# A change to a kernel

A Trainium2 kernel in raw Bass. Each change is traced through the code before it is run; then its result is given, and at the end why.

## The inputs

From the reference program:

~~~python
D_MODEL = 1024
BATCH = 1
SEQ = 256
DEPTH = 2
HEAD_DIM = 64
BLOCK = 128
A_Q_HEADS = 8
A_KV_HEADS = 2
A_GROUP = A_Q_HEADS // A_KV_HEADS
A_WINDOW = 128
B_HEADS = 8
C_HEADS = 16
C_PATTERNS = ((128, 1), (512, 4), (2048, 16))
MEM_LEN = 256
X_HEADS = 4
X_HEAD_DIM = D_MODEL // X_HEADS
D_FF = 2816
RMS_EPS = 1e-6
A_Q_W = A_Q_HEADS * HEAD_DIM
A_KV_W = A_KV_HEADS * HEAD_DIM
B_W = B_HEADS * HEAD_DIM
EVEN_IN = A_Q_W + 2 * A_KV_W + 3 * B_W
EVEN_MIX = A_Q_W + B_W
ODD_IN = 3 * C_HEADS * HEAD_DIM
ODD_MIX = C_HEADS * HEAD_DIM
EPS = 1e-6
A_HEADS = 8
A_DHEAD = 64
A_QK = A_HEADS * 2 * A_DHEAD
A_V = A_HEADS * 2 * A_DHEAD
Q_BLOCK = 128
M_HEADS = 8
M_DQK = 64
M_DV = 128
M_QK = M_HEADS * M_DQK
M_V = M_HEADS * M_DV
CONV_K = 4
CHUNK = 64
F_BIAS_OFFSET = 3.0
FFN_SCALE = 0.5
SPLIT_SIZES = [A_QK, A_QK, A_V, M_QK, M_QK, M_V, M_V, M_HEADS, M_HEADS, 2 * D_MODEL]
SPLIT_IDX = [int(v) for v in np.cumsum(SPLIT_SIZES)[:-1]]
C_IN = int(sum(SPLIT_SIZES))
def setup_inputs(seed=0):
    out = dict(first_inputs(seed))
    for name, value in second_inputs(seed + 1).items():
        if name != "x":
            out[name + "_2"] = value
    return out
def setup_inputs(seed=0):
    import zlib
    import numpy as np
    out = dict(_drawn_inputs(seed))
    spreads = {}
    factors = {'ffn1_norm': 2.839,
     'ev_q_gain': 8.0,
     'ev_k_gain': 8.0,
     'od_q_gain': 8.0,
     'od_k_gain': 8.0,
     'xa_norm': 8.0,
     'xa_mem_norm': 7.409,
     'xa_q_gain': 8.0,
     'xa_k_gain': 8.0,
     'ffn2_norm': 3.619,
     'attn_lam_q1_2': 34.71,
     'conv_b_2': 32.739,
     'igate_b_2': 200.0,
     'gate_b_2': 64.0,
     'ffn2_norm_post_2': 19.989,
     'ev_sinks': 8.0,
     'ffn1_norm_pre_2': 8.0,
     'ffn1_norm_post_2': 8.0,
     'mix_norm_pre_2': 5.994,
     'attn_lam_q2_2': 7.668,
     'attn_lam_k2_2': 8.0,
     'attn_norm_w_2': 8.0,
     'fgate_b_2': 4.374,
     'mlstm_norm_w_2': 8.0,
     'mix_norm_post_2': 8.0,
     'ffn2_norm_pre_2': 5.098}
    for name, (base, spread) in spreads.items():
        noise = np.random.default_rng([zlib.crc32(name.encode()), seed]).standard_normal(out[name].shape)
        drawn = base * np.exp(spread * noise) if base else spread * noise
        out[name] = __import__('jax').numpy.asarray(drawn.astype(out[name].dtype))
    for name, factor in factors.items():
        out[name] = (out[name] * factor).astype(out[name].dtype)
    return out
~~~

## The kernel

This version passes the check below. Parts that the changes do not touch are left out, as marked.

~~~python
import math
from contextlib import ExitStack
import numpy as np
import concourse.bass as bass
from concourse import mybir
F32 = mybir.dt.float32
F32R = mybir.dt.float32r
ALU = mybir.AluOpType
ACT = mybir.ActivationFunctionType
AX = mybir.AxisListType
P = 128
D = 1024
T = 256
C = D // P
DFF = 2816
FJ = DFF // P
HD = 64
# ... lines 18 to 20 left out
RING = 6
AHEAD = 4
FFN_TILES = 3 * FJ
C_PATTERNS = ((128, 1), (512, 4), (2048, 16))
# ... lines 25 to 53 left out
def make_constants():
# ... lines 55 to 70 left out
    count = sum(((d >= 0) & (d % dil == 0) & (d // dil <= w // dil)).astype(np.int64) for w, dil in C_PATTERNS)
    log = np.log(np.maximum(count, 1)).astype(np.float32)
    biasc = [np.where(count > 0, -s * d.astype(np.float32) + log, np.float32(FAR)) for s in slopes(16)]
    both = [np.ascontiguousarray(np.concatenate(b, 1).astype(np.float32)) for b in (biasa, biasc)]
# ... lines 75 to 78 left out
    return con, both[0], both[1], heads
# ... lines 80 to 83 left out
class Tally:
    def __init__(self):
        self.count = {}
    def next(self, sem, k=1):
        self.count[sem] = self.count.get(sem, 0) + k
        return self.count[sem]
    def so_far(self, sem):
        return self.count.get(sem, 0)
def build(nc, stream_d, x_d, mem_d, vec_d, con_d, biasa_d, biasc_d, heads_d, out_d, stages=STAGES):
    total = sum(TILES[s] for s, _ in stages)
    with ExitStack() as ctx:
        def sb(name, shape, dt=F32):
            return ctx.enter_context(nc.sbuf_tensor(name, shape, dt))
        def sem(name):
            return ctx.enter_context(nc.semaphore(name))
        raw = sb("raw", [P, RAW, D])
        sb("gap_a", [P, 40])
        a_two = sb("a", [P, C, 2, T], F32R)
        sb("gap_b", [P, 64])
        b_two = sb("b", [P, C, 2, T], F32R)
        a_hi, a_lo = a_two[:, :, 0, :], a_two[:, :, 1, :]
        b_hi, b_lo = b_two[:, :, 0, :], b_two[:, :, 1, :]
# ... lines 106 to 114 left out
        pt = sb("pt", [P, 2, 2 * T])
# ... lines 116 to 118 left out
        sil = sb("sil", [P, 2, T])
        hmid = sb("hmid", [P, 2, T])
        sb("gap_w", [P, 12])
        w_hi = sb("w_hi", [P, RING, D], F32R)
        w_lo = sb("w_lo", [P, RING, D], F32R)
# ... lines 124 to 133 left out
        lam = sb("lam", [P, 8])
        lamt = sb("lamt", [P, HD])
        eps = sb("eps", [P, 7])
        one = sb("one", [P, 1])
        warmed = sb("warmed", [P, 1])
        n_consts = 8
        x_updates = C * len(stages)
        bank = [ctx.enter_context(nc.psum_tensor(f"bank{i}", [P, 512], F32)) for i in range(8)]
# ... lines 142 to 149 stand in the diff
        ident = con[:, CON["ident"]:CON["ident"] + P]
        after = con[:, CON["after"]:CON["after"] + P]
        strict = con[:, CON["strict"]:CON["strict"] + 384]
        future = con[:, CON["future"]:CON["future"] + 384]
        causal = con[:, CON["causal"]:CON["causal"] + 384]
        def gain(name, c=0):
            return vec[:, VEC[name] + c:VEC[name] + c + 1]
        def acc(c):
            return bank[c // 2][:, (c % 2) * T:(c % 2 + 1) * T]
# ... lines 159 to 165 stand in the diff
        norm_hi, norm_lo, mem_hi, mem_lo = sem("norm_hi"), sem("norm_lo"), sem("mem_hi"), sem("mem_lo")
        rcol_mm, rcol_ready = sem("rcol_mm"), sem("rcol_ready")
        w_evac, v_ready = sem("w_evac"), sem("v_ready")
        hsq, hss, hroot, hrecip, h_bc, qk_ready = (sem("hsq"), sem("hss"), sem("hroot"), sem("hrecip"), sem("h_bc"),
                                                   sem("qk_ready"))
        s_mm, max_done, exp_done, recip_done = sem("s_mm"), sem("max_done"), sem("exp_done"), sem("recip_done")
        p_ready, a_part, a_ready = sem("p_ready"), sem("a_part"), sem("a_ready")
        tr_done, pt_ready = sem("tr_done"), sem("pt_ready")
        o_done, o_hi, o_lo, o_out = sem("o_done"), sem("o_hi"), sem("o_lo"), sem("o_out")
        zb_mm, zb_ready, tb_ready, sp_ready = sem("zb_mm"), sem("zb_ready"), sem("tb_ready"), sem("sp_ready")
        af_mm, e_ready, ex_ready, ab_ready = sem("af_mm"), sem("e_ready"), sem("ex_ready"), sem("ab_ready")
        g_x, g_sp, g_rows, gcol_mm, gcol_ready = (sem("g_x"), sem("g_sp"), sem("g_rows"), sem("gcol_mm"),
                                                  sem("gcol_ready"))
        conv_ready, silu_qk = sem("conv_ready"), sem("silu_qk")
        mb_mm, st_mm, d_ready, wt_ready, eb_ready = (sem("mb_mm"), sem("st_mm"), sem("d_ready"), sem("wt_ready"),
                                                     sem("eb_ready"))
        pm_ready, nd_mm, hm_ready = sem("pm_ready"), sem("nd_mm"), sem("hm_ready")
        mo_ready, ym_ready, lam_sum, lam_exp = sem("mo_ready"), sem("ym_ready"), sem("lam_sum"), sem("lam_exp")
        sp_hi, sp_lo, gate_ready, mrg_ready = sem("sp_hi"), sem("sp_lo"), sem("gate_ready"), sem("mrg_ready")
        y_ready = sem("y_ready")
        gain_loaded, par_loaded, con_loaded = sem("gain_loaded"), sem("par_loaded"), sem("con_loaded")
        x_loaded = [sem(f"x_loaded{half}") for half in range(2)]
        mem_loaded, bias_loaded = sem("mem_loaded"), sem("bias_loaded")
        act_step, dve_step, pool_step, out_done = sem("act_step"), sem("dve_step"), sem("pool_step"), sem("out_done")
        def groups_of(kind):
            if kind == "even":
                return [dict(maps=[([t], [4], slice(HD * m, HD * m + HD), t + 4 * m) for m in range(2)],
                             outs=[(m, HD * m, HD, HD * m, 0) for m in range(2)], dst=[t]) for t in range(4)]
            if kind == "odd":
                return [dict(maps=[([t], [8 + t], slice(HD * m, HD * m + HD), 2 * t + m) for m in range(2)],
                             outs=[(m, P * t + HD * m, HD, HD * m, 0) for m in range(2)], dst=[t]) for t in range(8)]
            if kind == "xa":
                return [dict(maps=[([8 + 2 * h, 9 + 2 * h], [2 * h, 2 * h + 1], slice(0, P), None)],
                             outs=[(0, T * h + P * m, P, 0, T * m) for m in range(2)], dst=[2 * h, 2 * h + 1])
                        for h in range(4)]
            return [dict(maps=[([h], [8 + h], slice(HD * m, HD * m + HD), None) for m in range(2)],
                         outs=[(0, P * h, P, 0, 0)], dst=[h]) for h in range(8)]
        T_BANK, O_BANK = 4, 6
# ... lines 204 to 237 left out
        def before(kind, layer):
# ... lines 239 to 248 left out
            def vh(i, half):
                return ("vh", "a" if kind == "odd" or kind == "even" else "b", "x" if kind in ("odd", "even") else "m", v, i, half)
# ... lines 251 to 313 left out
        def hn_squares(name, g):
            if name in ("diff", "lstm"):
                return sq[:, 4 * (g % 2) + 2:4 * (g % 2) + 4, :]
            return (hmid, sil)[g % 2][:, :, :]
        blk = ctx.enter_context(nc.Block())
        @blk.sync
        def _(sp):
            def load(n, slot):
                sp.dma_start(raw[:, slot, :], stream_d[n]).then_inc(raw_loaded[slot], 16)
            for n in range(3):
                load(n, n)
            for half in range(2):
                part = slice(half * C // 2, (half + 1) * C // 2)
                sp.dma_start(x[:, part, :], x_d[:, part, :]).then_inc(x_loaded[half], 16)
# ... lines 328 to 341 left out
        def _(pe):
            t = Tally()
            at = [0]
            turn = [0]
            last_read = [None, None]
            qk_of = {}
            evac_of = {}
            v_of = {}
            v_out = [None]
            tail_out = {}
# ... lines 352 to 358 stand in the diff
            def wait_split(n):
                pe.wait_ge(hi_split, n + 1)
                pe.wait_ge(lo_split, n + 1)
            def w_tile(n, slot, out, hi, lo, ready=None):
                wait_split(n)
                for c in range(C):
                    if ready:
                        ready(c)
                    wh, wl = w_hi[:, slot, c * P:(c + 1) * P], w_lo[:, slot, c * P:(c + 1) * P]
                    mm(out, wh, hi[:, c, :], c == 0, False)
# ... lines 369 to 385 stand in the diff
                if last_read[k]:
                    pe.wait_ge(*last_read[k])
                last_read[k] = (read_by, t.next(read_by, count))
                return bank[W_BANKS[k]]
            def three(buf, tiles, where):
                k, n = turn[0] % 2, at[0]
                outs = [bank[i] for i in where or (W_BANKS[k], W_BANKS[1 - k], T_BANK)]
                hi, lo = act_of[buf]
                ready = fresh.pop(buf)
# ... lines 395 to 400 left out
                for c in range(C):
                    ready(c)
                    for i in range(3):
                        slot = (n + i) % RING
                        wh, wl = w_hi[:, slot, c * P:(c + 1) * P], w_lo[:, slot, c * P:(c + 1) * P]
                        mm(outs[i][:, 0:T], wh, hi[:, c, :], c == 0, False)
                        mm(outs[i][:, 0:T], wh, lo[:, c, :], False, False)
                        last = mm(outs[i][:, 0:T], wl, hi[:, c, :], False, c == C - 1)
                        if c == C - 1:
                            last.then_inc(tile_mm, 1)
                at[0] += 3
            def w_next(buf, read_by, where=None):
# ... lines 413 to 417 left out
                w_tile(at[0], at[0] % RING, out[:, 0:T], *act_of[buf], fresh.pop(buf, None))
                at[0] += 1
            def v_half(buf, half):
                if half == 0:
                    v_out[0] = w_bank(v_ready, 2)
                out = v_out[0]
                hi, lo = act_of[buf]
                assert buf not in fresh
                wait_split(at[0])
                slot = at[0] % RING
                for e in range(4):
                    c = 4 * half + e
                    wh, wl = w_hi[:, slot, e * T:(e + 1) * T], w_lo[:, slot, e * T:(e + 1) * T]
                    for b in range(2):
                        o, tok = out[:, b * T:(b + 1) * T], slice(b * P, b * P + P)
                        mm(o, hi[:, c, tok], wh, c == 0 and b == 0, False, True)
                        mm(o, lo[:, c, tok], wh, False, False, True)
                        last = mm(o, hi[:, c, tok], wl, False, c == C - 1, True)
                last.then_inc(tile_mm, 1)
# ... lines 437 to 458 left out
                return lambda c: pe.wait_ge(s, base + c + 1)
            def pairs(base):
                return lambda c: pe.wait_ge(sp_lo, base + c // 2 + 1) if c % 2 == 0 else None
            def once(s, value):
                return lambda c: pe.wait_ge(s, value) if c == 0 else None
            def ffn(k, after_mixer):
                base = k * FJ
# ... lines 466 to 488 stand in the diff
                    for c in range(C):
                        out = acc(c)
                        wh, wl = w_hi[:, slot, c * P:(c + 1) * P], w_lo[:, slot, c * P:(c + 1) * P]
                        mm(out, wh, h[0][:, jj, :], first and c % 2 == 0, False, True)
                        mm(out, wh, h[1][:, jj, :], False, False, True)
                        last = mm(out, wl, h[0][:, jj, :], False, final, True)
# ... lines 495 to 514 stand in the diff
                    down(n, n % RING, j % 2, base + j, final=j == FJ - 1)
                at[0] += FFN_TILES
                if k >= 4:
                    for c in range(C):
                        sum_chunk(c)
                t.next(x_ready, C)
            def unit(kind, *u):
                if kind == "w":
# ... lines 523 to 529 left out
                elif kind == "v":
                    for half in range(2):
                        v_half(u[0], half)
# ... lines 533 to 551 left out
            def head_sums(name, i, layer, a, b):
# ... lines 553 to 563 left out
                else:
                    tiles = range(1 if a == b else 2)
                    outs = [bank[STAT][64 * pair + 32 * e:64 * pair + 32 * e + 32, 0:T] for e in tiles]
                    for e in tiles:
                        last = mm(outs[e], mat, s[:, e, :], True, name != "lstm", True)
                    if name == "lstm":
                        for e in tiles:
                            last = mm(outs[e], mat, den2[:, 2 * i + e, :], False, True, True)
# ... lines 572 to 578 left out
            def head_spread(name, layer, group):
# ... lines 580 to 583 left out
                outs = [bank[k] for k in spread_banks(name, group[-1][0]) if k is not None]
                if len(outs) == 1:
# ... lines 586 to 590 left out
                    outs.append(bank[W_BANKS[k]])
                for p, (i, a, b) in enumerate(group):
                    qk_of[a] = qk_of[b] = t.next(qk_ready)
                    if p and len(outs) == 2:
                        pe.wait_ge(h_bc, t.so_far(h_bc))
                    for e in range(1 if a == b else 2):
                        part = slice(64 * p + 32 * e, 64 * p + 32 * e + 32)
                        out = outs[2 * p + e][:, 0:T] if len(outs) == 4 else outs[e][:, p * T:(p + 1) * T]
                        last = mm(out, spread[part, :], r[part, :], True, True)
# ... lines 600 to 603 left out
            def attention(kind, layer):
# ... lines 605 to 611 left out
                def scores(g):
# ... lines 613 to 621 left out
                    for b, (lo, hi) in enumerate(spans(kind)):
                        for e in range(len(maps[0][0])):
                            for m, (qs, ks, part, _) in enumerate(maps):
                                last = mm(bank[2 * (g % 2) + m][:, lo:hi], z[part, qs[e], b * P:(b + 1) * P],
                                          z[part, ks[e], 0:hi - lo], e == 0, e == len(qs) - 1)
                                if b == 1 and e == len(qs) - 1:
                                    last.then_inc(s_mm, 1)
                def values(g):
# ... lines 630 to 640 left out
                    outs = groups[g]["outs"]
                    order = [(kb, o) for o in outs for kb in range(2)] if kind == "xa" else [(kb, o) for kb in range(2) for o in outs]
                    for kb, (m, vc, width, row, col) in order:
                        p = pt[:, (n_sets * g + m) % 2, :]
# ... lines 645 to 666 left out
                def outputs(tile, c0, c1):
                    hi, lo = act_of["a" if kind == "xa" else "b"]
                    pe.wait_ge(o_lo, base[o_lo] + (c1 - 1) // (C // len(groups)) + 1)
                    tail_part(tile, hi, lo, c0, c1)
# ... lines 671 to 708 left out
            def stick():
# ... lines 710 to 725 left out
                for h in range(8):
# ... lines 727 to 729 left out
                    col = slice(P + HD * h, P + HD * h + HD)
# ... lines 731 to 735 left out
            def lstm(layer):
                g, m, nm = sil[0:8, 0, :], sil[0:8, 1, :], hmid[0:8, 1, :]
# ... lines 738 to 746 left out
                def rows(h):
# ... lines 748 to 754 left out
                    part = slice(HD * (h % 2), HD * (h % 2) + HD)
                    q, k = z[part, 16 + h // 2, :], z[part, 20 + h // 2, :]
# ... lines 757 to 777 left out
            def tail(buf, ready, read_by=x_ready):
                fresh[buf] = ready
                for _ in range(C):
                    w_next(buf, read_by)
            def tail_part(tile, hi, lo, c0, c1):
                if c0 == 0:
                    tail_out[tile] = (w_bank(x_ready, 1) if tile < 2 else bank[TAIL_BANK], at[0] % RING)
# ... lines 785 to 787 left out
                out, slot = tail_out[tile]
                for c in range(c0, c1):
                    wh, wl = w_hi[:, slot, c * P:(c + 1) * P], w_lo[:, slot, c * P:(c + 1) * P]
                    mm(out[:, 0:T], wh, hi[:, c, :], c == 0, False)
                    mm(out[:, 0:T], wh, lo[:, c, :], False, False)
                    last = mm(out[:, 0:T], wl, hi[:, c, :], False, c == C - 1)
                if c1 == C:
                    last.then_inc(tile_mm, 1)
            def mixer(kind, layer):
# ... lines 797 to 801 left out
                    unit(*u)
                if kind == "even":
                    pe.wait_ge(v_ready, v_of[0])
                if kind in ("even", "odd"):
                    pe.wait_ge(qk_ready, t.so_far(qk_ready))
                pe.wait_ge(rcol_ready, t.so_far(rcol_ready))
                pe.wait_ge(w_evac, t.so_far(w_evac))
                for _ in att[0]:
# ... lines 810 to 816 stand in the diff
                    last_read[:] = [None, None]
                    tail("b", once(o_lo, t.so_far(o_lo)))
                    return
                if kind != "mix":
                    pe.wait_ge(o_lo, t.so_far(o_lo))
                    for tile in range(3):
                        tail_part(tile, *act_of["b"], 6, C)
                    for _ in range(C - 3):
# ... lines 825 to 851 left out
        def _(act):
# ... lines 853 to 867 left out
            def split(m, raw_slot, slot, count_raw, used=True):
                act.wait_ge(raw_loaded[raw_slot], count_raw)
                if used:
                    act.wait_ge(tile_mm, m - (RING - 1))
                nc.scalar.copy(w_hi[:, slot, :], raw[:, raw_slot, :]).then_inc(hi_split, 1)
            def split_to(m):
                while done[0] < min(m, total):
                    n = done[0]
                    split(n, n % RAW, n % RING, 16 * (n // RAW + 1), n >= RING)
# ... lines 877 to 884 left out
            def high(hi, source, name, c, signal):
                nc.scalar.activation(hi[:, c, :], source, ACT.Copy, scale=gain(name, c)).then_inc(signal, 1)
# ... lines 887 to 889 left out
                nc.scalar.activation(warmed[:, :], one[:, :], f).then_inc(act_step, 1)
                t.next(act_step)
            def square(c, source):
                nc.scalar.activation(sq[:, c, :], source, ACT.Square).then_inc(sq_made, 1)
            def x_high(name, c):
                act.wait_ge(x_ready, t.next(x_ready))
                if name:
                    high(high_of["a"], x[:, c, :], name, c, norm_hi)
# ... lines 898 to 911 stand in the diff
                    nc.scalar.copy(high_of["b"][:, jj, :], hmid[:, jj, :]).then_inc(hhi_done, 1)
# ... lines 913 to 935 stand in the diff
                split_to(n0 + 8)
                silu(1, base + 1)
                h_high(1, base + 1)
                first = n0 + 4 + AHEAD
                rounds = (FJ - 2) // 4
                if n0 + FFN_TILES == total:
                    rounds -= 1
                with act.Fori(0, rounds) as i:
                    for u in range(4):
                        def splits(e, u=u):
                            m = first + 3 * u + e
                            split(i * 12 + m, m % RAW, m % RING, i * (16 * (12 // RAW)) + 16 * (m // RAW + 1))
                        step(u % 2, i * 12 + (n0 + 4 + 3 * u), i * 4 + (base + 2 + u), splits)
                done[0] = first + 12 * rounds
                for j in range(2 + 4 * rounds, FJ):
                    split_to(n0 + 3 * j + 1 + AHEAD)
                    step(j % 2, n0 + 3 * j - 2, base + j, None)
# ... lines 953 to 957 left out
                if k >= 4:
                    for g in range(C // 2):
                        if g < 3:
                            act.wait_ge(acc_done, t.so_far(acc_done) - 2 + g)
                        else:
                            act.wait_ge(tile_mm, at[0])
# ... lines 964 to 968 left out
            def unit(kind, *u):
# ... lines 970 to 981 left out
                elif kind in ("v", "vh"):
# ... lines 983 to 988 left out
                    act.wait_ge(tile_mm, at[0])
# ... lines 990 to 1016 left out
                elif kind == "split":
                    i = u[0]
                    act.wait_ge(qk_ready, qk_of[2 * i])
                    nc.scalar.copy(high_of["b"][:, 2 * i:2 * i + 2, :], z[:, 2 * i:2 * i + 2, :]).then_inc(sp_hi, 1)
                elif kind == "gated":
                    i = u[0]
                    act.wait_ge(ym_ready, t.next(ym_ready))
                    act.wait_ge(tile_mm, gates_end[0])
                    nc.scalar.copy(high_of["a"][:, 2 * i:2 * i + 2, :], z[:, 8 + 2 * i:10 + 2 * i, :]).then_inc(sp_hi, 1)
# ... lines 1026 to 1060 left out
            def attention(kind, layer):
# ... lines 1062 to 1068 left out
                def exps(g):
                    if g >= 2:
                        act.wait_ge(recip_done, base[recip_done] + g - 1)
                    for m, (_, _, _, head) in enumerate(groups[g]["maps"]):
# ... lines 1073 to 1078 left out
                        for b, (lo, hi) in enumerate(spans(kind)):
                            p = score[:, g % 2, m, lo:hi]
                            source, sign = (bank[2 * (g % 2)][:, lo:hi], 1.0) if kind == "xa" else (p, -1.0)
                            last = nc.scalar.activation(p, source, ACT.Exp, bias=nmx[:, k, b:b + 1], scale=sign,
# ... lines 1083 to 1087 left out
                def turned(g, m):
# ... lines 1089 to 1092 left out
                    nc.scalar.copy(pt[:, ts % 2, 0:cols], bank[T_BANK][:, 0:cols]).then_inc(pt_ready, 1)
                def result(g):
# ... lines 1095 to 1098 left out
                    if kind == "mix":
                        nc.scalar.copy(z[:, dst[0], :], src[:, 0, :]).then_inc(o_out, 1)
                    else:
                        nc.scalar.copy(high_of[into][:, dst[0]:dst[0] + n, :], src).then_inc(o_hi, 1)
# ... lines 1103 to 1124 left out
            def stick():
# ... lines 1126 to 1136 left out
                for g in range(4):
                    act.wait_ge(o_done, t.next(o_done))
                    nc.scalar.copy(high_of["b"][:, 4 + g, :], bank[g][:, 0:T]).then_inc(o_hi, 1)
            def gates():
                act.wait_ge(g_x, t.next(g_x))
                xf, e = hmid[0:8, 0, :], hmid[0:8, 1, :]
# ... lines 1143 to 1145 left out
            def lstm(layer):
                act.wait_ge(gcol_mm, t.next(gcol_mm))
                nc.scalar.copy(gcol[:, :], bank[1][:, 0:16]).then_inc(gcol_ready, 1)
# ... lines 1149 to 1151 left out
                for h in range(8):
# ... lines 1153 to 1155 left out
                    nc.scalar.activation(pt[:, h % 2, 0:T], bank[1][:, 0:T], ACT.Exp).then_inc(eb_ready, 1)
# ... lines 1157 to 1172 left out
            def mixer(kind, layer, following):
# ... lines 1174 to 1213 left out
                def part(k):
                    act.wait_ge(mrg_ready, t.next(mrg_ready))
                    nc.scalar.copy(high_of["b"][:, k, :], z[:, 16 + k, :]).then_inc(sp_hi, 1)
                for k in range(C):
                    next_tile()
                    if k:
                        part(k - 1)
                part(C - 1)
                for k in range(C):
                    next_tile()
                    out = bank[W_BANKS[(turn[0] + k) % 2]][:, 0:T]
                    act.wait_ge(tile_mm, at[0])
                    square(k, out)
                    nc.scalar.copy(z[:, 8 + k, :], out).then_inc(y_ready, 1)
# ... lines 1228 to 1249 left out
        def _(dve):
# ... lines 1251 to 1260 left out
            def minus(out, a, hi):
                return nc.vector.tensor_tensor(out, a, hi.bitcast(F32), ALU.subtract)
            def split(m, raw_slot, slot):
                dve.wait_ge(hi_split, m + 1)
                minus(w_lo[:, slot, :], raw[:, raw_slot, :], w_hi[:, slot, :]).then_inc(lo_split, 1)
            def split_to(m):
                while done[0] < min(m, total):
                    split(done[0], done[0] % RAW, done[0] % RING)
# ... lines 1269 to 1279 left out
            def low(hi, lo, source, name, c, made, signal):
                dve.wait_ge(made, t.next(made))
                nc.vector.scalar_tensor_tensor(lo[:, c, :], source, gain(name, c), hi[:, c, :].bitcast(F32),
                                               ALU.mult, ALU.subtract).then_inc(signal, 1)
            def add_squares():
                base = t.so_far(sq_made)
                t.next(sq_made, C)
                for c in range(C // 2 + 1, C):
                    dve.wait_ge(sq_made, base + c + 1)
                    ins = nc.vector.tensor_tensor(sq[:, C // 2, :], sq[:, C // 2, :], sq[:, c, :], ALU.add)
# ... lines 1290 to 1297 left out
            def residual(c, source, factor):
                nc.vector.scalar_tensor_tensor(x[:, c, :], source, factor, x[:, c, :], ALU.mult, ALU.add)\
                    .then_inc(x_ready, 1)
            def post_norm(source, name, following):
# ... lines 1302 to 1304 left out
                def add(c):
                    dve.wait_ge(dve_step, base + c + 1)
                    nc.vector.tensor_tensor(x[:, c, :], temp[:, c, :], x[:, c, :], ALU.add).then_inc(x_ready, 1)
                t.next(sq_made, C)
                base = t.so_far(dve_step)
                t.next(dve_step, C)
                for c in range(C + 2):
                    if c < C:
                        nc.vector.scalar_tensor_tensor(temp[:, c, :], source(c), gain(name, c), r, ALU.mult, ALU.mult)\
                            .then_inc(dve_step, 1)
                    if 1 <= c <= C:
                        add(c - 1)
                    x_low(following, c - 2)
# ... lines 1318 to 1374 stand in the diff
                first = n0 + 4 + AHEAD
                rounds = (FJ - 2) // 4
                if n0 + FFN_TILES == total:
                    rounds -= 1
                with dve.Fori(0, rounds) as i:
                    for u in range(4):
# ... lines 1381 to 1391 stand in the diff
                    post_norm(acc, f"post{k}", following)
                else:
                    for c in range(C):
                        if c < 6:
                            dve.wait_ge(acc_done, t.so_far(acc_done) + c // 2 + 1)
                        else:
                            dve.wait_ge(tile_mm, at[0])
                        residual(c, acc(c), 0.5)
# ... lines 1400 to 1403 left out
            def unit(kind, *u):
                if kind == "w":
                    norm, tile = u[1:3]
                    out = bank[u[3] if len(u) > 3 else W_BANKS[turn[0] % 2]]
                    dve.wait_ge(tile_mm, at[0] + 1)
                    nc.vector.tensor_tensor(z[:, tile, :], out[:, 0:T], rstd[norm][:, :], ALU.mult).then_inc(w_evac, 1)
# ... lines 1410 to 1412 left out
                elif kind == "trio":
                    _, norm, tiles, where = u
                    n, k = at[0], turn[0] % 2
                    outs = [bank[i] for i in where or (W_BANKS[k], W_BANKS[1 - k], T_BANK)]
                    next_tile()
                    factors(rstd[norm][:, :], True)
                    dve.wait_ge(tile_mm, n + 3)
                    for i, tile in enumerate(tiles):
                        if i == 2:
                            next_tile()
                        nc.vector.tensor_tensor(z[:, tile, :], outs[i][:, 0:T], rstd[norm][:, :], ALU.mult).then_inc(w_evac, 1)
# ... lines 1424 to 1457 left out
            def head_reciprocal(name, i, layer, a, b):
# ... lines 1459 to 1469 left out
                nc.vector.scalar_tensor_tensor(z[:, a, :], z[:, a, :], gains[0], r, ALU.mult, ALU.mult).then_inc(dve_step, 1)
                t.next(dve_step)
                nc.vector.scalar_tensor_tensor(z[:, b, :], z[:, b, :], gains[1], r, ALU.mult, ALU.mult).then_inc(qk_ready, 1)
                t.next(qk_ready)
            def head_scale(name, layer, group):
                outs = [bank[k] for k in spread_banks(name, group[-1][0]) if k is not None]
                if len(outs) == 1:
                    outs.append(bank[W_BANKS[turn[0] % 2]])
                    turn[0] += 1
                dve.wait_ge(h_bc, t.next(h_bc, len(group)))
                for p, (i, a, b) in enumerate(group):
                    gains = head_norm_of(name, i, layer)[2]
                    for e, tile in enumerate((a,) if a == b else (a, b)):
                        r = outs[2 * p + e][:, 0:T] if len(outs) == 4 else outs[e][:, p * T:(p + 1) * T]
                        last = nc.vector.scalar_tensor_tensor(z[:, tile, :], z[:, tile, :], gains[e], r, ALU.mult, ALU.mult)
# ... lines 1485 to 1489 left out
            def attention(kind, layer):
# ... lines 1491 to 1496 left out
                def biased(g):
                    for m, (_, _, _, head) in enumerate(groups[g]["maps"]):
# ... lines 1499 to 1501 left out
                        if kind == "xa":
                            chain(nc.vector.tensor_reduce(mx[:, k, :], src.rearrange("p (b n) -> p b n", b=2), AX.X, ALU.max))
                            nc.vector.tensor_scalar(nmx[:, k, :], mx[:, k, :], -1.0, None, ALU.mult).then_inc(max_done, 1)
# ... lines 1505 to 1507 left out
                        for b, (lo, hi) in enumerate(spans(kind)):
                            last = nc.vector.tensor_tensor_reduce(
                                score[:, g % 2, m, lo:hi], src[:, lo:hi], bias_of(kind, head)[:, lo:hi],
                                -(HD ** -0.5) if kind == "mix" else -1.0,
                                nsink[:, head:head + 1] if kind == "even" else -FAR, ALU.add, ALU.min, nmx[:, k, b:b + 1])
# ... lines 1513 to 1516 left out
                def reciprocals(g):
# ... lines 1518 to 1520 left out
                    if kind == "even":
                        chain(nc.vector.tensor_tensor(sums, sums, es[:, k:k + nm, :], ALU.add))
                    last = nc.vector.reciprocal(out, sums)
                    if kind == "mix":
                        chain(last)
                        last = nc.vector.tensor_scalar(rr[:, k + 1, :], rr[:, k + 1, :], lam[:, 5:6], None, ALU.mult)
                    last.then_inc(recip_done, 1)
                def combine(g):
                    dve.wait_ge(a_part, base[a_part] + g + 1)
                    dve.wait_ge(recip_done, base[recip_done] + g + 1)
                    for b, (lo, hi) in enumerate(spans(kind)):
                        p0, p1 = (score[:, g % 2, m, lo:hi] for m in range(2))
                        last = nc.vector.scalar_tensor_tensor(p0, p0, rr[:, 2 * (g % 2), b:b + 1], p1, ALU.mult, ALU.add)
# ... lines 1534 to 1566 left out
            def stick():
# ... lines 1568 to 1570 left out
                two = strict.unsqueeze(1).to_broadcast([P, 2, 384])
                for h in range(8):
                    dve.wait_ge(zb_mm, t.next(zb_mm))
                    nc.vector.tensor_scalar(zb[:, h, :], bank[h][:, 0:384], HD ** -0.5, None, ALU.mult)\
                        .then_inc(zb_ready, 1)
                t.next(zb_ready, 8)
                for g in range(4):
                    dve.wait_ge(tb_ready, t.next(tb_ready))
                    pair = slice(2 * g, 2 * g + 2)
                    chain(nc.vector.scalar_tensor_tensor(tb[:, pair, :], zb[:, pair, :], 0.0, tb[:, pair, :],
                                                         ALU.max, ALU.add))
                    nc.vector.tensor_tensor(cb[:, pair, :], tb[:, pair, :], two, ALU.mult).then_inc(sp_ready, 1)
# ... lines 1583 to 1587 left out
                for g in range(4):
                    dve.wait_ge(ex_ready, t.next(ex_ready))
                    pair = slice(2 * g, 2 * g + 2)
                    nc.vector.tensor_tensor(zb[:, pair, :], zb[:, pair, :], two, ALU.mult).then_inc(ab_ready, 1)
# ... lines 1592 to 1594 left out
            def gates(layer, step):
                xf, e, g, m = hmid[0:8, 0, :], hmid[0:8, 1, :], sil[0:8, 0, :], sil[0:8, 1, :]
                if step == 0:
                    dve.wait_ge(w_evac, t.so_far(w_evac))
                    chain(nc.vector.tensor_copy(xf, z[32:40, 48, :]))
                    nc.vector.tensor_scalar(xf, xf, vec[0:8, VEC[f"fb{layer}"]:VEC[f"fb{layer}"] + 1], -1.0,
                                            ALU.add, ALU.mult).then_inc(g_x, 1)
                elif step == 1:
                    dve.wait_ge(g_sp, t.next(g_sp))
                    chain(nc.vector.scalar_tensor_tensor(e, xf, 0.0, e, ALU.max, ALU.add))
                    chain(nc.vector.tensor_tensor_scan(xf, heads[:, 8 * P:8 * P + T], e, 0.0, ALU.mult, ALU.add))
# ... lines 1606 to 1625 left out
            def lstm(layer):
# ... lines 1627 to 1629 left out
                def distance(h):
# ... lines 1631 to 1634 left out
                    nc.vector.scalar_tensor_tensor(w[:, 0:T], rows[:, 0:T], gcol[:, h:h + 1], future[:, 0:T],
                                                   ALU.subtract, ALU.add).then_inc(dve_step, 1)
                    t.next(dve_step)
                    nc.vector.scalar_tensor_tensor(w[:, T:T + P], rows[:, P:T], gcol[:, 8 + h:9 + h], future[:, T:T + P],
                                                   ALU.subtract, ALU.add).then_inc(d_ready, 1)
                def result(h):
# ... lines 1641 to 1647 left out
                    nc.vector.scalar_tensor_tensor(den2[:, h, :], e, EPS, e, ALU.mult, ALU.mult).then_inc(hm_ready, 1)
# ... lines 1649 to 1663 left out
            def mixer(kind, layer, following):
# ... lines 1665 to 1680 left out
                if kind != "mix":
                    for c in range(C):
                        next_tile()
                        dve.wait_ge(tile_mm, at[0])
# ... lines 1685 to 1694 left out
                for k in range(C):
                    for u in projection_between(k - 1, layer):
                        unit(*u)
                    dve.wait_ge(tile_mm, at[0] + 1)
                    dve.wait_ge(gate_ready, base + k + 1)
                    nc.vector.tensor_tensor(z[:, 16 + k, :], bank[W_BANKS[turn[0] % 2]][:, 0:T], z[:, 32 + k, :],
                                            ALU.mult).then_inc(mrg_ready, 1)
# ... lines 1702 to 1704 left out
                def part(k):
                    dve.wait_ge(sp_hi, t.next(sp_hi))
                    minus(low_of["b"][:, k, :], z[:, 16 + k, :], high_of["b"][:, k, :]).then_inc(sp_lo, 1)
                for k in range(C):
                    next_tile()
                    dve.wait_ge(tile_mm, at[0])
# ... lines 1711 to 1737 left out
            nc.vector.tensor_scalar(nsink[:, :], vec[:, VEC["sinks"]:VEC["sinks"] + 8], -1.0, None, ALU.mult).then_inc(dve_step, 1)
# ... lines 1739 to 1748 left out
        def _(pool):
# ... lines 1750 to 1765 left out
            def unit(kind, *u):
# ... lines 1767 to 1778 left out
                elif kind == "gated":
# ... lines 1780 to 1784 left out
                    nc.gpsimd.tensor_tensor(out, out, z[:, 24 + 2 * i:26 + 2 * i, :], ALU.mult).then_inc(ym_ready, 1)
# ... lines 1786 to 1827 left out
            def spread(n, pieces, out, source, size, signal):
                for i in range(pieces):
                    pool.wait_ge(tile_mm, n + 8 * i + 1)
                    pool.dma_start(out[:, size * i:size * (i + 1), :], source[:, size * i:size * (i + 1), :])\
                        .then_inc(signal, 16)
            qk_of = {}
            n0 = 0
            for half in range(2):
                pool.wait_ge(x_loaded[half], 16)
# ... lines 1837 to 1975 left out
~~~

## The check

Each version is built for the chip and then run in the instruction-level simulator with its race detector on. The run must end, and the outputs must be finite and agree with the reference within bounds. A version can fail by a data race, a semaphore race, a deadlock, NaN or inf, wrong values, a read of memory that it has not written, or a refusal by the build. The simulator fills memory that was never written with NaN and refuses most reads of bytes that still belong to an earlier tile.

## Change 1, to the kernel above

~~~diff
--- before.py
+++ after.py
@@ -142,8 +142,9 @@
         W_BANKS = (5, 7)
         STAT = 6
         FFN_STAT = 3
-        def ffn_banks(j, after_mixer):
-            return (4 + 2 * (j % 2), 2 if j == 0 and after_mixer else 5 + 2 * (j % 2))
+        def gate_up_of(j, after_mixer):
+            half = slice(T, 2 * T) if j < 2 else slice(0, T)
+            return bank[4 + 2 * (j % 2)][:, half], bank[2 if j == 0 and after_mixer else 5 + 2 * (j % 2)][:, half]
         ones = con[:, CON["ones"]:CON["ones"] + P]
         halves = con[:, CON["halves"]:CON["halves"] + 32]
         pairs_of, whole_of = (con[:, CON[name]:CON[name] + P] for name in ("pairs", "whole"))
@@ -159,7 +160,6 @@
         raw_loaded = [sem(f"raw_loaded{i}") for i in range(RAW)]
         hi_split, lo_split, tile_mm, acc_done = sem("hi_split"), sem("lo_split"), sem("tile_mm"), sem("acc_done")
         gate_read, up_read = sem("gate_read"), sem("up_read")
-        gate_rest, up_rest, gate_scaled, up_scaled = sem("gate_rest"), sem("up_rest"), sem("gate_scaled"), sem("up_scaled")
         silu_done, hmul_done, hhi_done, hlo_done = sem("silu_done"), sem("hmul_done"), sem("hhi_done"), sem("hlo_done")
         x_ready, sq_made, sq_first, sq_second = sem("x_ready"), sem("sq_made"), sem("sq_first"), sem("sq_second")
         ss_ready, root_ready, rstd_ready = sem("ss_ready"), sem("root_ready"), sem("rstd_ready")
@@ -352,7 +352,6 @@
             stat_read = [0]
             att = [None]
             act_of = {"a": (a_hi, a_lo), "b": (b_hi, b_lo)}
-            two_of = {"a": a_two, "b": b_two}
             fresh = {}
             def mm(out, lhsT, rhs, start, stop, shared=False):
                 return nc.tensor.matmul(out, lhsT, rhs, start=start, stop=stop, skip_group_check=shared)
@@ -369,17 +368,6 @@
                     mm(out, wh, lo[:, c, :], False, False)
                     last = mm(out, wl, hi[:, c, :], False, c == C - 1)
                 return last.then_inc(tile_mm, 1)
-            def pair_tile(n, slot, out, two, ready=None):
-                wait_split(n)
-                for c in range(C):
-                    if ready:
-                        ready(c)
-                    wh, wl = w_hi[:, slot, c * P:(c + 1) * P], w_lo[:, slot, c * P:(c + 1) * P]
-                    both = two[:, c, :, :].rearrange("p a t -> p (a t)")
-                    if c < C - 1:
-                        mm(out, wh, both, c == 0, False)
-                    mm(out[:, 0:T], wl, two[:, c, 0, :], False, False)
-                return mm(out, wh, both, False, True).then_inc(tile_mm, 1)
             def w_bank(read_by, count):
                 k = turn[0] % 2
                 turn[0] += 1
@@ -466,23 +454,24 @@
                 n0 = at[0]
                 ready = each(norm_lo)
                 def first_three():
-                    outs = [bank[i] for i in (*ffn_banks(0, after_mixer), ffn_banks(1, after_mixer)[0])]
+                    outs = [*gate_up_of(0, after_mixer), gate_up_of(1, after_mixer)[0]]
                     for i in range(3):
                         wait_split(n0 + i)
                     for c in range(C):
                         ready(c)
-                        both = a_of[0][:, c, :, :].rearrange("p a t -> p (a t)")
                         for i in range(3):
                             slot = (n0 + i) % RING
                             wh, wl = w_hi[:, slot, c * P:(c + 1) * P], w_lo[:, slot, c * P:(c + 1) * P]
-                            mm(outs[i][:, :], wh, both, c == 0, False, True)
-                            last = mm(outs[i][:, 0:T], wl, a_of[0][:, c, 0, :], False, c == C - 1, True)
+                            mm(outs[i], wh, hi[:, c, :], c == 0, False, True)
+                            mm(outs[i], wh, lo[:, c, :], False, False, True)
+                            last = mm(outs[i], wl, hi[:, c, :], False, c == C - 1, True)
                             if c == C - 1:
                                 last.then_inc(tile_mm, 1)
-                def gate_up(n, slot, u, J):
+                def gate_up(n, slot, j, J):
                     for part, freed in ((0, gate_read), (1, up_read)):
-                        pe.wait_ge(freed, J - 1)
-                        pair_tile(n + part, (slot + part) % RING, bank[ffn_banks(u, False)[part]][:, :], a_of[0])
+                        if j >= 4:
+                            pe.wait_ge(freed, J - 1)
+                        w_tile(n + part, (slot + part) % RING, gate_up_of(j, False)[part], hi, lo)
                 def down(n, slot, jj, J, first=False, final=False):
                     wait_split(n)
                     pe.wait_ge(hlo_done, J + 1)
@@ -495,20 +484,20 @@
                         if final and c % 2 and c < C - 1:
                             last.then_inc(acc_done, 1)
                     last.then_inc(tile_mm, 1)
-                a_of, h = [two_of["a"]], act_of["b"]
+                (hi, lo), h = act_of["a"], act_of["b"]
                 s0 = n0 % RING
                 first_three()
                 sum_squares(FFN_STAT)
-                pair_tile(n0 + 3, (s0 + 3) % RING, bank[ffn_banks(1, False)[1]][:, :], a_of[0])
-                gate_up(n0 + 4, (s0 + 4) % RING, 0, base + 2)
+                w_tile(n0 + 3, (s0 + 3) % RING, gate_up_of(1, False)[1], hi, lo)
+                gate_up(n0 + 4, (s0 + 4) % RING, 2, base + 2)
                 pe.wait_ge(root_ready, t.so_far(root_ready))
                 down(n0 + 6, s0, 0, base, first=True)
-                gate_up(n0 + 7, (s0 + 1) % RING, 1, base + 3)
+                gate_up(n0 + 7, (s0 + 1) % RING, 3, base + 3)
                 down(n0 + 9, (s0 + 3) % RING, 1, base + 1)
                 with pe.Fori(0, (FJ - 4) // 2) as i:
                     for u in range(2):
                         n, slot, J = i * 6 + (n0 + 10 + 3 * u), (s0 + 10 + 3 * u) % RING, i * 2 + (base + 4 + u)
-                        gate_up(n, slot, u, J)
+                        gate_up(n, slot, 4 + u, J)
                         down(n + 2, (slot + 2) % RING, u, J - 2)
                 for j in (FJ - 2, FJ - 1):
                     n = n0 + FFN_TILES - FJ + j
@@ -810,7 +799,6 @@
                     pass
                 if kind == "xa":
                     act_of["a"], act_of["b"] = act_of["b"], act_of["a"]
-                    two_of["a"], two_of["b"] = two_of["b"], two_of["a"]
                 if kind == "even":
                     stick()
                 if kind == "even":
@@ -898,14 +886,8 @@
                     square(c, x[:, c, :])
             def ffn(k, following, after_mixer):
                 base, n0 = k * FJ, at[0]
-                def gate_rest_of(j, n):
-                    act.wait_ge(tile_mm, n + 1)
-                    nc.scalar.copy(pt[:, j % 2, 0:T], bank[ffn_banks(j, after_mixer)[0]][:, T:2 * T]).then_inc(gate_rest, 1)
-                def up_rest_of(j, n):
-                    act.wait_ge(tile_mm, n + 1)
-                    nc.scalar.copy(pt[:, j % 2, T:2 * T], bank[ffn_banks(j, after_mixer)[1]][:, T:2 * T]).then_inc(up_rest, 1)
                 def silu(jj, J):
-                    act.wait_ge(gate_scaled, J + 1)
+                    act.wait_ge(gate_read, J + 1)
                     nc.scalar.activation(sil[:, jj, :], sil[:, jj, :], ACT.Silu).then_inc(silu_done, 1)
                 def h_high(jj, J):
                     act.wait_ge(hmul_done, J + 1)
@@ -913,23 +895,16 @@
                 def step(u, n, J, splits):
                     if splits:
                         splits(0)
-                    gate_rest_of(2 + u, n)
-                    if splits:
                         splits(1)
-                    up_rest_of(2 + u, n + 1)
                     silu(u, J)
                     if splits:
                         splits(2)
                     act.wait_ge(tile_mm, n + 3)
                     h_high(u, J)
                 split_to(n0 + 5)
-                gate_rest_of(0, n0)
-                up_rest_of(0, n0 + 1)
                 root(rstd["x"][:, :], 1.0 / D, 0, FFN_STAT)
                 warm(ACT.Silu)
                 split_to(n0 + 6)
-                gate_rest_of(1, n0 + 2)
-                up_rest_of(1, n0 + 3)
                 silu(0, base)
                 split_to(n0 + 7)
                 h_high(0, base)
@@ -1318,57 +1293,43 @@
             def ffn(k, following, after_mixer):
                 base, n0 = k * FJ, at[0]
                 r = rstd["x"][:, :]
-                def gate_add(j, J):
-                    jj = j % 2
-                    dve.wait_ge(gate_rest, J + 1)
-                    nc.vector.tensor_tensor(sil[:, jj, :], bank[ffn_banks(j, after_mixer)[0]][:, 0:T], pt[:, jj, 0:T], ALU.add)\
+                def gate_scale(j, n):
+                    dve.wait_ge(tile_mm, n + 1)
+                    nc.vector.tensor_tensor(sil[:, j % 2, :], gate_up_of(j, after_mixer)[0], r, ALU.mult)\
                         .then_inc(gate_read, 1)
-                def up_add(j, J):
-                    jj = j % 2
-                    dve.wait_ge(up_rest, J + 1)
-                    nc.vector.tensor_tensor(hmid[:, jj, :], bank[ffn_banks(j, after_mixer)[1]][:, 0:T], pt[:, jj, T:2 * T],
-                                            ALU.add).then_inc(up_read, 1)
-                def gate_scale(jj, J):
-                    dve.wait_ge(gate_read, J + 1)
-                    nc.vector.tensor_tensor(sil[:, jj, :], sil[:, jj, :], r, ALU.mult).then_inc(gate_scaled, 1)
-                def up_scale(jj, J):
+                def up_scale(j, n):
+                    dve.wait_ge(tile_mm, n + 1)
+                    nc.vector.tensor_tensor(hmid[:, j % 2, :], gate_up_of(j, after_mixer)[1], r, ALU.mult)\
+                        .then_inc(up_read, 1)
+                def product(jj, J):
                     dve.wait_ge(up_read, J + 1)
-                    nc.vector.tensor_tensor(hmid[:, jj, :], hmid[:, jj, :], r, ALU.mult).then_inc(up_scaled, 1)
-                def product(jj, J):
-                    dve.wait_ge(up_scaled, J + 1)
                     dve.wait_ge(silu_done, J + 1)
                     nc.vector.tensor_tensor(hmid[:, jj, :], sil[:, jj, :], hmid[:, jj, :], ALU.mult)\
                         .then_inc(hmul_done, 1)
                 def h_low(jj, J):
                     dve.wait_ge(hhi_done, J + 1)
                     minus(low_of["b"][:, jj, :], hmid[:, jj, :], high_of["b"][:, jj, :]).then_inc(hlo_done, 1)
-                def step(u, J, splits):
+                def step(u, n, J, splits):
                     if splits:
                         splits(0)
-                    gate_add(2 + u, J)
+                    gate_scale(2 + u, n)
                     if splits:
                         splits(1)
-                    gate_scale(u, J)
-                    up_add(2 + u, J)
-                    up_scale(u, J)
+                    up_scale(2 + u, n + 1)
                     product(u, J)
                     if splits:
                         splits(2)
                     h_low(u, J)
                 split_to(n0 + 5)
-                gate_add(0, base)
-                up_add(0, base)
                 factors(r, True)
-                gate_scale(0, base)
-                up_scale(0, base)
+                gate_scale(0, n0)
+                up_scale(0, n0 + 1)
                 split_to(n0 + 6)
                 product(0, base)
-                gate_add(1, base + 1)
-                up_add(1, base + 1)
+                gate_scale(1, n0 + 2)
+                up_scale(1, n0 + 3)
                 h_low(0, base)
-                gate_scale(1, base + 1)
                 split_to(n0 + 7)
-                up_scale(1, base + 1)
                 product(1, base + 1)
                 split_to(n0 + 8)
                 h_low(1, base + 1)
@@ -1381,11 +1342,11 @@
                         def splits(e, u=u):
                             m = first + 3 * u + e
                             split(i * 12 + m, m % RAW, m % RING)
-                        step(u % 2, i * 4 + (base + 2 + u), splits)
+                        step(u % 2, i * 12 + (n0 + 4 + 3 * u), i * 4 + (base + 2 + u), splits)
                 done[0] = first + 12 * rounds
                 for j in range(2 + 4 * rounds, FJ):
                     split_to(n0 + 3 * j + 1 + AHEAD)
-                    step(j % 2, base + j, None)
+                    step(j % 2, n0 + 3 * j - 2, base + j, None)
                 at[0] += FFN_TILES
                 split_to(at[0] + AHEAD)
                 if k >= 4:
~~~

### Trace

Step 1. Hunks in order.
- `ffn_banks` becomes `gate_up_of`: j<2 takes columns T:2T, other j takes 0:T. Banks stay 4 and 6 for gate, and 5 and 7 for up, with 2 for up at j=0 after a mixer.
- `gate_rest`, `up_rest`, `gate_scaled` and `up_scaled` go.
- `two_of`, `pair_tile` and the xa swap of `two_of` go.
- PE `first_three` issues three N=256 products per c into one half.
- PE `gate_up` waits on `gate_read`/`up_read` only for `j >= 4`, and uses `w_tile`.
- ACT loses its copies of bank halves into `pt`, and `silu` now waits on `gate_read`.
- DVE reads PSUM directly and multiplies by r after `factors`. `step` gains n.

Step 2. Arithmetic. The old tile held wh·hi plus wl·hi in 0:T and wh·lo in T:2T, and later added the halves. The new `w_tile` adds wh·hi, wh·lo and wl·hi in one 256-column group, starting at c=0. The sum is the same product. At T=256 each output is 1 KiB, half a bank. The `hi, lo` names used by `first_three` and `gate_up` are bound by `(hi, lo), h = act_of["a"], act_of["b"]` before either call. For xa, `act_of` is still swapped. No value fault appears.

Step 3. Does a start flag damage another half? The Trainium skill's PSUM page says that a first matmul clears written bits over the whole 2 KiB bank, but leaves the data. `first_three` places its three tiles in banks 4, 5 (or 2) and 6. Tile n0+3 takes bank 7. The group of j=0 in bank 4 has ended when tile n0+4 starts in the same bank, and nothing accumulates into the upper half afterwards. The bits are harmless here.

Step 4. Tile numbering on DVE. The prelude reads gate 0 at `tile_mm` n0+1, up 0 at n0+2, gate 1 at n0+3 and up 1 at n0+4. The first loop step passes n=n0+4, which is gate 2 at n0+5 and up 2 at n0+6. PE issues n0+4, n0+5, down n0+6, then n0+7 and n0+8, so the numbers agree. A middle trip, j=6, gives n=n0+16, equal to PE's n0+10+6. The last, j=21, gives `n0 + 3*21 - 2` = n0+61, and PE's i=8, u=1 gives n0+10+48+3 = n0+61. All match.

Step 5. Steady reuse of PSUM. For j=4, J is base+4, and PE waits for `gate_read` >= base+3, so the read of j=2 in bank 4 is done. The same holds for `up_read` and bank 5. At j=21, J-1 is base+20, which is the read of j=19. Closed by `pe.wait_ge(freed, J - 1)`.

Step 6. SBUF reuse. At j=2, DVE writes `sil[:, 0, :]` after `product(0)`, and that product waited on `silu_done`, so ACT had finished there. `up_scale` writes `hmid[:, 0, :]` after `h_low(0)`, whose `hhi_done` wait covers ACT's read. On ACT, the removed `tile_mm` waits precede the prelude `h_high`. That write now follows `hmul_done`, reached through DVE's wait on `tile_mm` n0+1, after the earlier PE readers of b. `product` waits on both `up_read` and `silu_done`, so the removal of `up_scaled` leaves no gap.

Step 7. Is `rstd` ready for `gate_scale(0, n0)`? `factors(r, True)` stands directly before it, as it stands before the direct scaling in the `trio` unit. Its body is left out, so nothing is claimed from it.

Step 8. The removed wait on j=2 and j=3. Formerly `gate_up(n0+4, ..., base + 2)` waited for `gate_read` >= base+1. Now j=2 skips that wait. PE writes `bank[4][:, 0:T]` while DVE's read of `bank[4][:, T:2T]` may still be pending. Does another wait order them?
- PE before tile n0+4: `wait_split(n0+4)` needs `hi_split` and `lo_split` at n0+5. DVE supplies these in `split_to(n0 + 5)`, ahead of `factors` and `gate_scale(0, n0)`.
- PE does not wait on `root_ready` for this FFN's own root until after both tiles of j=2.
- DVE's `gate_scale(0, n0)` waits only for `tile_mm` n0+1, which PE met before tile n0+4.
Nothing printed orders the two in either direction. The addresses differ by 1 KiB, but both accesses use bank 4 and all four quadrants.

Step 9. Do different columns excuse it? The Trainium skill's PSUM page says a TensorE write and a VectorE read on one bank and quadrant at once raise a collision, disjoint columns included, and returns wrong data. The printed kernel otherwise guards by bank: `acc_done` rises only at odd c, when both halves of an accumulator bank are finished, and `s_mm` rises only after the second span.

Step 10. Can they overlap in time? After `sum_squares`, PE does tile n0+3 (24 matmuls of 256 columns, about 2.6 µs at the cold 1.2 GHz rate, about 1.3 µs in issue gaps when warm), then tile n0+4 for as long again. Meanwhile ACT takes the root, DVE the reciprocal, and then DVE reads bank 4. That chain is likely of a few microseconds, so the read may fall within tile n0+4. No printed line keeps it out.

Step 11. The other skipped waits.
- Up of j=2, bank 5 lower: PE needs `lo_split` n0+6, and DVE's `split_to(n0 + 6)` comes after `up_scale(0, n0 + 1)` on its strict FIFO. The data need of that split closes it, given in-order completion on that queue.
- j=3, banks 6 and 7: PE first does down 0, waiting for `hlo_done` base+1. `h_low(0)` follows `gate_scale(1)` and `up_scale(1)` on DVE. Closed.
- Bank 2 after a mixer: the same `hlo_done` wait precedes the accumulator start. Closed.
So the hole is bank 4 alone, once per FFN.

Step 12. Deadlock. PE waits at j=4 for reads of j=2, and DVE makes those from tiles n0+4 and n0+5, issued earlier. ACT's `silu(0)` needs `gate_read` base+1, which needs only tile n0 and the root. No cycle appears.

Step 13. Weighing. Values, counts and liveness hold. The one open access is PE tile n0+4 writing the lower half of bank 4 against DVE's `gate_scale(0, n0)` reading its upper half, since the `gate_read` wait was dropped for j<4. A check that counts PSUM bank conflicts as races should report it first. The remaining chance of a pass lies in a check by bytes, or in a schedule where the two miss each other.

Verdict before the run: it fails with a data race (chance of passing: 30 in 100).

### Result

The version failed with a data race.

~~~text
PsumBankConflict: PSUM bank conflict (core 0): DVE READ(bank4) and the earlier PE WRITE(bank4) both use PSUM bank 4, partitions 0-31, and nothing orders them: the earlier instruction is PE instruction #115 and engine DVE is only synchronized with PE instructions through #74.
Prior Instruction I-261 :  PE Matmult out=[dt.float32@bank4_set:[[512, 128], [1, 256]]] in=[dt.float32r@a_set+2816:[[4096, 128], [1, 256]], dt.float32r@w_hi_set+4736:[[6144, 128], [1, 128]]] start_tensor_calc=False stop_tensor_calc=False tile_size=(128, 128) tile_position=(0, 0) 
Current Instruction I-17572 : DVE TensorTensor wait:S[tile_mm]>=1 out=[dt.float32@sil_set:[[512, 128], [1, 256]]] in=[dt.float32@bank4_set+256:[[512, 128], [1, 256]], dt.float32@rstd_x_set:[[256, 128], [1, 256]]] op=AluOpType.mult  update:S[gate_read]++1
~~~

## Trying a fix

Step 8 found it: PE #115 writes bank4 from a_set+2816 and w_hi_set+4736 (c=5 low part, slot 4, so tile n0+4 with n0=0), while the DVE read at bank4_set+256, waiting tile_mm>=1, is `gate_scale(0, n0)`. Removing `if j >= 4:` restores the bank guard.

~~~diff
--- before.py
+++ after.py
@@ -470,6 +470,5 @@
                 def gate_up(n, slot, j, J):
                     for part, freed in ((0, gate_read), (1, up_read)):
-                        if j >= 4:
-                            pe.wait_ge(freed, J - 1)
+                        pe.wait_ge(freed, J - 1)
                         w_tile(n + part, (slot + part) % RING, gate_up_of(j, False)[part], hi, lo)
                 def down(n, slot, jj, J, first=False, final=False):
~~~

For j=2 PE now waits until `gate_read` and `up_read` reach base+1, and for j=3 base+2, so bank users are ordered. DVE needs only tiles n0 to n0+3 and the root for those reads, and PE has issued `sum_squares` before it waits. No cycle appears. The halves, direct reads and single scaling stay. What remains is a second conflict in left-out lines that the first report hid. Chance of passing: 88 in 100.

The patched version passed the check.

The run confirms that with the wait back nothing in the kernel is left unordered for the check; the patched version was not run on a chip. The patch cures the fault. It gives up the early start of tile n0+4 and takes back one line of the change. By step 11 the waits of up 2 and of j=3 are redundant; no run tested them apart. In the forecast, "DVE needs only tiles n0 to n0+3 and the root for those reads" is false: DVE's `split_to(n0 + 5)` stands before the reads of j=0, and `split_to(n0 + 6)` and `product(0, base)`, with its wait on `silu_done`, also stand before `gate_scale(1, n0 + 2)`. No cycle follows from that.

## Why change 1 failed

The Trainium skill's PSUM page counts a conflict by bank and quadrant. It measured errors and wrong reads with disjoint columns too, so a chip is harmed when the two accesses overlap in time. In the passing kernel the same `pe.wait_ge(freed, J - 1)` covered j=2, and `gate_add(0, base)`, which stood ahead of `factors`, met it. Returning to columns 0:T alone would cure nothing.

The trace in hindsight. The verdict before the run was right. Step 8 decided it, naming the very pair, and step 9 gave the bank rule. Step 10 is false: "24 matmuls of 256 columns, about 2.6 µs at the cold 1.2 GHz rate, about 1.3 µs in issue gaps when warm". By the skill's gap formula, 24 × 256/1.2 ns is about 5.1 µs cold, and 24 × (256/2.4 + 2.5) ns about 2.6 µs warm. Its chain length of "a few microseconds" was a guess, as `factors` and `sum_squares` are left out; the verdict did not need it. Step 7 also stopped at left-out lines. Step 8 has one false detail: "DVE supplies these" holds for `lo_split` only, since ACT's copy raises `hi_split`; DVE's `split_to(n0 + 5)` still comes before `gate_scale(0, n0)`, so the finding stands. Step 12 is false where it says that `gate_read` base+1 "needs only tile n0 and the root": DVE's `split_to(n0 + 5)` stands before that read. No cycle follows from that either. The result settles the doubt of step 13: the checker works by bank, and by missing order. The closures in step 11 are not contradicted, but the patched version waits at those places too, so its pass does not test them.

To carry over. When a change puts successive tiles in different halves of one PSUM bank and drops the wait between them, look for an order by bank and quadrant between the accesses of different engines, here a TensorE write and a pending VectorE read, since disjoint columns do not separate them.
